# A change to a kernel

A Trainium2 kernel in Tile. Each change is traced through the code before it is run; then its result is given, and at the end why.

## The inputs

From the reference program:

~~~python
D_MODEL = 1024
BATCH = 1
SEQ = 256
DEPTH = 2
HEAD_DIM = 64
NSA_Q_HEADS = 6
NSA_KV_HEADS = 2
NSA_HPG = NSA_Q_HEADS // NSA_KV_HEADS
NSA_WIDTH = NSA_Q_HEADS * HEAD_DIM
N_BRANCH = 3
NSA_KV_COLS = N_BRANCH * 2 * NSA_KV_HEADS * HEAD_DIM
CMP_BLOCK = 32
CMP_STRIDE = 16
CMP_HIDDEN = 64
SEL_BLOCK = 64
SEL_TOP_N = 16
WINDOW = 512
FORCE_SCORE = 1.0e4
GLA_HEADS = 6
GLA_DK = 32
GLA_DV = 64
GLA_WIDTH = GLA_HEADS * GLA_DV
GLA_GATE_RANK = 16
GLA_GATE_NORM = 16.0
GLA_CHUNK = 64
POOL_WINDOWS = (2, 4, 8, 16)
POOL_GROUPS = 4
POOL_GROUP = 64
POOL_WIDTH = POOL_GROUPS * POOL_GROUP
MIX_WIDTH = NSA_WIDTH + GLA_WIDTH + POOL_WIDTH
SPLIT_SIZES = (NSA_WIDTH, NSA_KV_COLS, NSA_Q_HEADS * N_BRANCH,
               GLA_HEADS * GLA_DK, GLA_HEADS * GLA_DK, GLA_WIDTH, GLA_GATE_RANK, GLA_WIDTH,
               POOL_WIDTH)
P_IN = sum(SPLIT_SIZES)
D_FF = 4 * D_MODEL
ROPE_THETA = 500000.0
ROPE_DIM = HEAD_DIM // 4
Q_BLOCK = 128
SEL_Q_BLOCK = 32
LN_EPS = 1e-5
CONV_A = 4
def setup_inputs(seed=0):
    out = dict(first_inputs(seed))
    for name, value in second_inputs(seed + 1).items():
        if name != "x":
            out[name + "_2"] = value
    return out
def setup_inputs(seed=0):
    import zlib
    import numpy as np
    out = dict(_drawn_inputs(seed))
    spreads = {}
    factors = {'gla_b_gate': 8.0,
     'gla_norm_g': 8.0,
     'pool_scale': 8.0,
     'l0_lru_b_a_2': 39.829,
     'l0_lru_b_x_2': 8.0,
     'l0_ffn_conv_b_2': 5.399,
     'l1_ssm_conv_b_2': 7.753,
     'l1_ffn_conv_b_2': 8.0,
     'cmp_pos': 4.088}
    for name, (base, spread) in spreads.items():
        noise = np.random.default_rng([zlib.crc32(name.encode()), seed]).standard_normal(out[name].shape)
        drawn = base * np.exp(spread * noise) if base else spread * noise
        out[name] = __import__('jax').numpy.asarray(drawn.astype(out[name].dtype))
    for name, factor in factors.items():
        out[name] = (out[name] * factor).astype(out[name].dtype)
    return out
~~~

## The kernel

This version passes the check below. Parts that the changes do not touch are left out, as marked.

~~~python
from contextlib import ExitStack
import numpy as np
import concourse.bass as bass
import concourse.tile as tile
from concourse import mybir
F32 = mybir.dt.float32
F32R = mybir.dt.float32r
U32 = mybir.dt.uint32
AF = mybir.ActivationFunctionType
OP = mybir.AluOpType
AX = mybir.AxisListType
PSUM = bass.MemoryType.PSUM
L = 2
D = 1024
T1 = 256
NEG = -1.0e30
ALPHA = float(4.0 ** 0.25)
LN_EPS = 1e-5
WARM = 12
EPS = 1e-6
def _fm_chunks(w, per):
    k, m = w.shape
    n = m // (128 * per)
    a = w.reshape(k // 128, 128, n, per, 128)
    return np.ascontiguousarray(a.transpose(2, 1, 3, 0, 4)).reshape(n, 128, -1)
def _row_chunks(w, nk):
    k, m = w.shape
    a = w.reshape(k // (128 * nk), nk, 128, m)
    return np.ascontiguousarray(a.transpose(0, 2, 1, 3)).reshape(k // (128 * nk), 128, -1)
def _cols(v):
    return np.ascontiguousarray(np.asarray(v).reshape(-1, 128).T)
OFF = np.cumsum([0, 384, 768, 18, 192, 192, 384, 16, 384, 256])
# ... lines 33 to 46 left out
TM, FMC = _w_in_groups()
TMC = [len(g) for g in TM]
# ... lines 49 to 114 left out
def view(ap, off, dims):
    return bass.AP(tensor=ap.tensor, offset=ap.offset + off, ap=[list(ap.ap[0])] + [list(d) for d in dims])
def weights(a):
    def all_(name, piece=1024):
        for i in range(a[name].shape[0]):
            yield name, i, piece
# ... lines 121 to 149 left out
class Kern:
    def __init__(self, ctx, tc, a, vecs, nvec):
        self.ctx, self.tc, self.nc, self.a, self.vecs = ctx, tc, tc.nc, a, vecs
        E = ctx.enter_context
        self.const = E(tc.tile_pool(name="const", bufs=1))
        self.wraw = E(tc.tile_pool(name="wraw", bufs=3))
        self.whl = E(tc.tile_pool(name="whl", bufs=5))
        self.pp = E(tc.tile_pool(name="pp", bufs=1, space=PSUM))
        self.gi = 0
        self.nvec = nvec
        self.epst = {}
        self.order, self.raws = weights(a), []
    def tables(self, name, behind=None):
        with self.tc.issue_after(behind.ins) if behind else ExitStack():
            self.nc.scalar.preload_act_table_set(name)
    def eps(self, v):
        if v not in self.epst:
            t = self.const.tile([128, 1], F32, name=f"c{len(self.epst)}")
            self.nc.vector.memset(t, v)
            self.epst[v] = t
        return self.epst[v]
    def cload(self, name, pool=None, eng=None):
        ap = self.a[name]
        t = (pool or self.const).tile(list(ap.shape), F32, name=name)
        (eng or self.nc.sync).dma_start(t, ap)
        return t
    def v(self, name, k=0, p=128):
        o = self.vecs[name] + k
        return self.vec[0:p, o:o + 1]
    BANKS = {"mm": 2, "a": 2, "b": 1, "c": 1, "d": 2}
    GEMM = ("mm", "mm", "a", "a", "b", "c")
    def bank(self, tag="d"):
        return self.pp.tile([128, 512], F32, tag=tag, bufs=self.BANKS[tag], name=tag)
    def mbank(self):
        return self.bank("mm")
    def gbank(self):
        self.gi += 1
        return self.bank(self.GEMM[self.gi % len(self.GEMM)])
    def wchunk(self, ap, piece=1024):
        key, out = self.ready
        assert key == (ap.tensor.name, ap.offset, piece), (key, ap.tensor.name, ap.offset, piece)
        self.advance()
        return out
    def fetch(self):
        nxt = next(self.order, None)
        if nxt:
            name, i, piece = nxt
            ap = self.a[name][i]
            n = ap.shape[-1]
            raw = self.wraw.tile([128, 2048], F32, tag="raw", name="raw")
            self.dma = self.nc.sync.dma_start(raw[:, :n], ap)
            self.raws.append(((ap.tensor.name, ap.offset, piece), raw, n, piece))
    def advance(self):
# ... lines 203 to 207 left out
        for s in range(0, n, piece):
            h = self.whl.tile([128, 1024], F32R, tag="wh", name="wh")[:, :piece]
            l = self.whl.tile([128, 1024], F32R, tag="wl", name="wl")[:, :piece]
# ... lines 211 to 215 left out
    def warm(self, n, x, behind=None):
        with self.tc.issue_after(behind.ins) if behind else ExitStack():
            d = self.bank()
            for _ in range(n):
                self.nc.tensor.matmul(d[:, 0:128], lhsT=x, rhs=x, start=True, stop=True)
    def mm3(self, out, lh, ll, rh, rl, first, last, **kw):
        mm = self.nc.tensor.matmul
        mm(out, lhsT=lh, rhs=rh, start=first, stop=False, **kw)
        mm(out, lhsT=lh, rhs=rl, start=False, stop=False, **kw)
        self.pe = mm(out, lhsT=ll, rhs=rh, start=False, stop=last, **kw)
    def split(self, xh, xl, x):
        self.nc.scalar.activation(xh, x, AF.Copy)
        self.nc.vector.tensor_tensor(xl, x, xh, op=OP.subtract)
    def layernorm(self, pool, h, g, b, xh, xl, after=None, nd=7):
        nc = self.nc
        V, A = nc.vector, nc.scalar
        nt = lambda name: pool.tile([128, 272], F32, name=name, tag=name, bufs=1)[:, :256]
        z0 = nt("z0")
        csb = pool.tile([128, 272], F32R, name="c", tag="u", bufs=2)[:, :256]
        acc = pool.tile([128, 512], F32, name="acc2", tag="acc2", bufs=1)
        state = {}
        def first(k, y):
            if k == 0:
                V.scalar_tensor_tensor(z0, h[:, 0], ALPHA, y, op0=OP.mult, op1=OP.add)
                cp = self.bank()
                nc.tensor.matmul(cp[:, :256], lhsT=self.ones, rhs=z0, start=True, stop=True)
                A.activation(csb, cp[:, :256], AF.Copy, scale=1.0 / 128)
                V.tensor_tensor(h[:, 0], z0, csb, op=OP.subtract)
            else:
                V.scalar_tensor_tensor(h[:, k], h[:, k], ALPHA, y, op0=OP.mult, op1=OP.add)
        def shift(o):
            nc.tensor.matmul(o, lhsT=self.minus, rhs=csb, start=False, stop=True)
        def add(k, y):
            V.tensor_tensor(h[:, k], y, h[:, k], op=OP.add)
        def stats(k):
            sq = pool.tile([128, 272], F32, name="sq", tag="sq", bufs=3)[:, :256]
# ... lines 252 to 294 left out
    def first_block(self, h, after, late):
        with ExitStack() as c:
            E, tc = c.enter_context, self.tc
            self.c1 = E(tc.tile_pool(name="c1", bufs=1))
            xh, xl = (x[:, :, 0:256] for x in self.X)
            nc = self.nc
            z = self.c1.tile([128, 6, 128], F32, name="azero")
# ... lines 302 to 309 left out
            self.vec = self.c1.tile([128, self.nvec[0]], F32, name="vec1")
            nc.sync.dma_start(self.vec, self.a["vec1"])
            self.k1 = k
            def consts(*names):
                for n in names:
                    k[n] = self.cload(n, self.c1)
            self.minus = self.c1.tile([128, 128], F32R, name="minus")
            nc.scalar.activation(self.minus, self.ident, AF.Copy, scale=-1.0)
            self.consts = [lambda: consts("rope", "rst", "icnt"), lambda: consts("ones64", "nmask", "gmask"), late]
            self.S = self.c1.tile([64, 3, 3, 128], F32, name="S")
            nc.gpsimd.memset(self.S, 0.0)
            self.upad = self.c1.tile([128, 2, 272], F32, name="upad")
            nc.gpsimd.memset(self.upad, 0.0)
            for l in range(L):
                with ExitStack() as c2:
                    self.p1 = c2.enter_context(tc.tile_pool(name="p1", bufs=1))
                    self.w1 = c2.enter_context(tc.tile_pool(name="w1", bufs=2))
                    self.mix1(l, h, xh, xl)
                with ExitStack() as c2:
                    self.p1 = c2.enter_context(tc.tile_pool(name="p1f", bufs=1))
                    self.w1 = c2.enter_context(tc.tile_pool(name="w1f", bufs=2))
                    self.ffn1(l, h, xh, xl, after)
    def mix1(self, l, h, xh, xl):
# ... lines 333 to 335 left out
        V, A = nc.vector, nc.scalar
        sm = p1.tile([128, 64 + 64 + 256 + 192], F32, name="sml", tag="sml", bufs=1)
        (nc.scalar if l else nc.sync).dma_start(sm, a[f"sm{l}"])
        cw1 = p1.tile([128, 2, 16, 64], F32, name="cw1", tag="cw1", bufs=1)
# ... lines 340 to 342 left out
        def stage(i):
            if l == 0:
                with self.tc.issue_after(self.dma.ins):
                    self.consts[i]()
                    if i == 1:
                        cw(nc.sync)
        w2, pos, pw, wg2 = sm[:, 0:64], sm[:, 64:128], sm[:, 128:384], sm[0:16, 384:576]
        def tok(n, evac):
            C = TMC[n]
# ... lines 352 to 368 left out
        def fm(n, evac):
            (wh, wl), = self.wchunk(a[f"winf{l}"][n])
            ps = self.mbank()[:, :256]
            for k in range(8):
                s = slice(k * 128, k * 128 + 128)
                self.mm3(ps, wh[:, s], wl[:, s], xh[:, k], xl[:, k], k == 0, k == 7)
            evac(ps)
        def rope(x):
            tab = k1["rope"]
            ra = w1.tile([128, 2, 6, 16], F32, name="ra", tag="ra", bufs=1)
            rb = w1.tile([128, 2, 6, 16], F32, name="rb", tag="rb", bufs=1)
            cosb = view(tab, 0, [[32, 2], [0, 6], [1, 16]])
            sa = view(tab, 16, [[32, 2], [0, 6], [1, 8]])
            sb = view(tab, 24, [[32, 2], [0, 6], [1, 8]])
            V.tensor_tensor(ra, x[:, :, :, 0:16], cosb, op=OP.mult)
            V.tensor_tensor(rb[:, :, :, 0:8], x[:, :, :, 8:16], sa, op=OP.mult)
            V.tensor_tensor(rb[:, :, :, 8:16], x[:, :, :, 0:8], sb, op=OP.mult)
            V.tensor_tensor(x[:, :, :, 0:16], ra, rb, op=OP.add)
        def to_T(dst, src):
            for j in range(3):
                b = self.bank()
                for t in range(2):
                    tr(b[:, t * 128:t * 128 + 128], src[:, t, 2 * j:2 * j + 2].rearrange("p a b -> p (a b)"))
                A.activation(dst[:, j], b[:, :256], AF.Copy)
        mh = p1.tile([128, 8, 256], F32R, name="mh", tag="mh")
        ml = p1.tile([128, 8, 256], F32R, name="ml", tag="ml")
        qsb = p1.tile([128, 2, 6, 64], F32, name="qsb", tag="tb")
        gsb = p1.tile([128, 2, 34], F32, name="gsb", tag="gsb")
        qT = p1.tile([128, 3, 256], F32, name="qT", tag="qT")
        def ev_q(t, ps):
            A.activation(qsb[:, t].rearrange("p a b -> p (a b)"), ps[:, :384], AF.Copy)
            V.tensor_copy(gsb[:, t], ps[:, 384:418])
        tok(1, ev_q)
        stage(0)
        glT = p1.tile([16, 256], F32, name="glT", tag="glT")
# ... lines 404 to 407 left out
        gq = p1.tile([64, 3, 256], F32, name="gq", tag="gq")
        gk = p1.tile([64, 3, 256], F32, name="gk", tag="gk")
        for p in range(3):
            def ev(ps, p=p):
                A.activation(gq[:, p], ps[0:64], AF.Copy)
                A.activation(gk[:, p], ps[64:128], AF.Copy)
            fm(1 + p, ev)
        stage(1)
        G = self.gla_front(l, gq, gk, glT, wg2)
        rope(qsb)
        to_T(qT, qsb)
        sg = p1.tile([128, 2, 18], F32, name="sg", tag="sg")
# ... lines 420 to 422 left out
        pl = p1.tile([128, 2, 256], F32, name="pl", tag="pl")
        ic = k1["icnt"].rearrange("p (a b) -> p a b", a=2)
        for p in range(2):
            u = up[:, p]
            fm(7 + p, lambda ps, u=u: A.activation(u[:, 16:], ps, AF.Copy))
            s2, s4, s8 = (w1.tile([128, 512], F32, name="P", tag="P", bufs=3) for _ in range(3))
# ... lines 429 to 442 left out
            t = w1.tile([128, 256], F32, name="pm", tag="og")
# ... lines 444 to 446 left out
        ksb = p1.tile([128, 2, 6, 64], F32, name="ksb", tag="gos")
        tok(0, lambda t, ps: A.activation(ksb[:, t].rearrange("p a b -> p (a b)"), ps[:, :384], AF.Copy))
        rope(ksb)
        kT = p1.tile([128, 3, 256], F32, name="kT", tag="kT")
        to_T(kT, ksb)
        vcT = p1.tile([128, 256], F32, name="vcT", tag="vcT")
        fm(0, lambda ps: A.activation(vcT, ps, AF.Copy))
        tb = [p1.tile([128, 16, 2, 15], F32, name=f"tb{j}", tag=f"tb{j}") for j in range(2)]
# ... lines 455 to 466 left out
        hx = w1.tile([128, 30], F32, name="hx", tag="hx")
        hu = w1.tile([128, 30], F32, name="hu", tag="hu")
# ... lines 469 to 482 left out
        kc = p1.tile([128, 15], F32, name="kc", tag="kc")
        vc = p1.tile([15, 128], F32, name="vc", tag="vc")
        A.activation(kc, cb[:, 0:15], AF.Copy)
        A.activation(vc, vb[0:15, 0:128], AF.Copy)
        vsb = p1.tile([128, 2, 256], F32, name="vsb", tag="vsb")
        tok(2, lambda t, ps: A.activation(vsb[:, t], ps[:, :256], AF.Copy))
        gv = p1.tile([128, 2, 384], F32, name="gv", tag="tb")
        tok(3, lambda t, ps: A.activation(gv[:, t], ps[:, :384], AF.Copy))
        gos = p1.tile([128, 3, 256], F32, name="gos", tag="gos")
        self.gla_back(l, G, gv, gos)
        self.nsa(l, qT, kT, kc, vsb, vc, sg, mh, ml)
        big = p1.tile([128, 2048], F32, name="big", tag="cw1")
        gs = big[:, 0:768].rearrange("p (a t) -> p a t", a=3)
        for p in range(3):
            og = w1.tile([128, 256], F32, name="og", tag="og")
# ... lines 498 to 504 left out
        def last(m, o):
            add(m, o)
            stats(m)
# ... lines 508 to 524 left out
    def ffn1(self, l, h, xh, xl, after):
        nc, a, p1, w1 = self.nc, self.a, self.p1, self.w1
        V, A = nc.vector, nc.scalar
        hh = p1.tile([128, 32, 256], F32R, name="hh", tag="hh")
        hl = p1.tile([128, 32, 256], F32R, name="hl", tag="hl")
        def relu2(m, o):
            r = w1.tile([128, 256], F32, name="r", tag="r")
            v = w1.tile([128, 256], F32, name="v", tag="v")
            A.activation(r, o, AF.Relu)
            V.tensor_tensor(v, r, r, op=OP.mult)
            self.split(hh[:, m], hl[:, m], v)
# ... lines 536 to 562 left out
    def sigm_from_neg(self, out, nx):
        A = self.nc.scalar
        A.activation(out, nx, AF.Exp)
        A.activation(out, out, AF.Ln, bias=1.0)
        A.activation(out, out, AF.Exp, scale=-1.0)
    def nsa(self, l, qT, kT, kc, vsb, vc, sg, mh, ml):
# ... lines 569 to 572 left out
        for t in range(2):
            W = 128 * (t + 1)
            q = slice(t * 128, t * 128 + 128)
            P = w1.tile([128, 6, 15], F32, name="pc", tag="pc")
# ... lines 577 to 583 left out
            m = w1.tile([128, 6], F32, name="cm", tag="cm")
# ... lines 585 to 594 left out
            for g in range(2):
# ... lines 596 to 598 left out
                cT = w1.tile([15, 384], F32, name="cT", tag="cT", bufs=1)
# ... lines 600 to 602 left out
            for h in range(3):
                for g in range(2):
# ... lines 605 to 607 left out
                    P = w1.tile([128, 512], F32, name="P", tag="P", bufs=3)
                    m = w1.tile([128, 2], F32, name="m2", tag="m2", bufs=4)
                    sm = w1.tile([128, 2], F32, name="s2", tag="s2", bufs=4)
# ... lines 611 to 625 left out
                    PT = w1.tile([128, 512], F32, name="PT", tag="PT", bufs=2)
# ... lines 627 to 634 left out
    def gla_front(self, l, gq, gk, glT, wg2):
        nc, p1, w1, k1 = self.nc, self.p1, self.w1, self.k1
        mm, V, A = nc.tensor.matmul, nc.vector, nc.scalar
        x = p1.tile([64, 3, 256], F32, name="gx", tag="ta")
        y = p1.tile([64, 3, 256], F32, name="gy", tag="gy")
        e = p1.tile([64, 3, 256], F32, name="ge", tag="ge")
        kt = p1.tile([128, 2, 192], F32, name="gkt", tag="gkt")
        dc = p1.tile([64, 3, 4], F32, name="dc", tag="dc")
# ... lines 643 to 669 left out
    def gla_back(self, l, G, gv, gos):
# ... lines 671 to 673 left out
        S = self.S
# ... lines 675 to 689 left out
        for t in range(2):
# ... lines 691 to 712 left out
            sq = w1.tile([128, 3, 128], F32, name="gsq", tag="gsq", bufs=1)
# ... lines 714 to 722 left out
NF = 22
SLOPES = [float(2.0 ** (-8.0 * (i + 1) / 16)) for i in range(16)]
def prep2(i, add, vec):
# ... lines 726 to 772 left out
    vec("dtb", np.tile(g("l1_dt_bias"), 4)[:, None])
    vec("alog", np.tile(g("l1_a_log"), 4)[:, None])
# ... lines 775 to 799 left out
class Kern2(Kern):
    def run(self, out):
        nc, a, tc = self.nc, self.a, self.tc
        E = self.ctx.enter_context
        st = E(tc.tile_pool(name="st", bufs=1))
        self.nrm = E(tc.tile_pool(name="nrm", bufs=1))
        h = st.tile([128, 8, T2], F32, name="h")
        self.X = [st.tile([128, 8, T2], F32R, name=n) for n in ("xh", "xl")]
# ... lines 808 to 816 left out
        v2 = st.tile([128, self.nvec[1]], F32, name="vec2")
        def late():
            nc.sync.dma_start(h[:, :, 0:16], a["metaT"].rearrange("p (k t) -> p k t", k=8))
            nc.sync.dma_start(v2, a["vec2"])
        w = self.vecs["mix_pre_norm0"]
        after, done = self.prenorm(h, lambda k: v2[:, w + k:w + k + 1], 0)
        self.first_block(x, after, late)
        self.vec = v2
        self.yn = E(tc.tile_pool(name="p2", bufs=1)).tile([128, 8, T2], F32, name="yn")
        wv = lambda name: lambda k: self.v(name, k)
        for l in range(2):
# ... lines 828 to 830 left out
            with ExitStack() as c2:
                self.p1 = c2.enter_context(tc.tile_pool(name=f"mx{l}", bufs=1))
                self.w1 = c2.enter_context(tc.tile_pool(name=f"mw{l}", bufs=2))
# ... lines 834 to 839 left out
            with ExitStack() as c2:
                self.p1 = c2.enter_context(tc.tile_pool(name=f"ff{l}", bufs=1))
                self.w1 = c2.enter_context(tc.tile_pool(name=f"fw{l}", bufs=2))
# ... lines 843 to 848 left out
    def rms_rstd(self, sqs, n, N, warm=False):
        nc = self.nc
        st = self.bank()[:, :N]
        for i, s in enumerate(sqs):
            last = nc.tensor.matmul(st, lhsT=self.ones, rhs=s, start=i == 0, stop=i == len(sqs) - 1)
        if warm:
            self.warm(WARM, self.ones, last)
        rs = self.nrm.tile([128, T2], F32, name="rs", tag="rs", bufs=1)[:, :N]
        nc.scalar.activation(rs, st, AF.Ln, scale=1.0 / n, bias=self.eps(EPS))
        self.last = nc.scalar.activation(rs, rs, AF.Exp, scale=-0.5)
        return rs
    def sumsq(self, state, k, x, N):
        nc = self.nc
        sq = self.nrm.tile([128, T2], F32, name="sq", tag="sq", bufs=3)[:, :N]
        nc.scalar.activation(sq, x, AF.Square)
        if k == 0:
            state["a"] = sq
        elif k < 7:
            acc = state["a"] if k > 1 else self.nrm.tile([128, T2], F32, name="acc", tag="acc", bufs=1)[:, :N]
            nc.vector.tensor_tensor(acc, state["a"], sq, op=OP.add)
            state["a"] = acc
        else:
            state["s"] = [state["a"], sq]
    def prenorm(self, h, w, lo):
        nc = self.nc
        N = T2 - lo
        state = {}
        def after(k):
            x = h[:, k, lo:]
            nc.scalar.activation(self.X[0][:, k, lo:], x, AF.Copy, scale=w(k))
            nc.vector.scalar_tensor_tensor(self.X[1][:, k, lo:], x, w(k), self.X[0][:, k, lo:], op0=OP.mult, op1=OP.subtract)
            self.sumsq(state, k, x, N)
        return after, lambda: self.rms_rstd(state["s"], D, N)
    def normalized(self, h, w, rs, lo, z, ks=range(8)):
        N = T2 - lo
        for k in ks:
            u = self.nrm.tile([128, T2], F32, name="u", tag="u", bufs=2)[:, :N]
            self.nc.vector.scalar_tensor_tensor(u, h[:, k, lo:], self.v(w, k), rs, op0=OP.mult, op1=OP.mult)
            self.split(z[0][:, k, lo:], z[1][:, k, lo:], u)
    def scaled(self, o, rs):
        N = o.shape[-1]
        t = self.w1.tile([128, T2], F32, name="so", tag="so", bufs=2)[:, :N]
        self.nc.vector.tensor_tensor(t, o, rs, op=OP.mult)
        return t
    def postnorm(self, h, w, lo):
        nc = self.nc
        N = T2 - lo
        y = self.yn
        state = {}
        def feed(k, ps, first=True, last=True):
            if first:
                if last:
                    self.sumsq(state, k, ps, N)
                nc.scalar.activation(y[:, k, :N], ps, AF.Copy, scale=self.v(w, k) if last else 1.0)
            else:
                state["w"] = True
                nc.vector.tensor_tensor(y[:, k, :N], ps, y[:, k, :N], op=OP.add)
                self.sumsq(state, k, y[:, k, :N], N)
        def finish(after):
            rs = self.rms_rstd(state["s"], D, N, True)
            for k in range(8):
                if "w" in state:
                    nc.vector.scalar_tensor_tensor(y[:, k, :N], y[:, k, :N], self.v(w, k), rs, op0=OP.mult, op1=OP.mult)
                else:
                    nc.vector.tensor_tensor(y[:, k, :N], y[:, k, :N], rs, op=OP.mult)
                nc.vector.tensor_tensor(h[:, k, lo:], h[:, k, lo:], y[:, k, :N], op=OP.add)
                after(k)
        return feed, finish
    def gemm_k(self, chunks, M, x, banks):
        nk = 8 // chunks.shape[0]
        for k in range(8):
            if k % nk == 0:
                pcs = self.wchunk(chunks[k // nk], 1024 if M == 512 else M)
            per = pcs[0][0].shape[-1] // M
            wh, wl = pcs[(k % nk) // per]
            for m, ps in enumerate(banks):
                s = slice((k % per) * M + m * 128, (k % per) * M + m * 128 + 128)
                self.mm3(ps, wh[:, s], wl[:, s], x[0][:, k], x[1][:, k], k == 0, k == 7)
    def ffn2(self, l, h, rs, lo, lo2, feed):
        nc, a, p1, w1 = self.nc, self.a, self.p1, self.w1
        V, A = nc.vector, nc.scalar
        N, N2 = T2 - lo, T2 - lo2
        sh = N - N2
        X = [x[:, :, lo:] for x in self.X]
        z = [p1.tile([128, 8, T2], F32R, name=f"fz{i}") for i in range(2)]
        Z = [x[:, :, lo:] for x in z]
        self.tables("gelu_apprx_tanh_and_others", self.last)
        hh = p1.tile([128, NF, T2], F32R, name="hh2", tag="hh2")
        hl = p1.tile([128, NF, T2], F32R, name="hl2", tag="hl2")
        def conv(o, t):
            y = w1.tile([128, T2], F32, name="cv", tag="cv", bufs=4)[:, :N2]
            A.activation(y, o[:, sh:], AF.Identity, scale=self.v(f"fcw2{l}", t), bias=self.v(f"fcb{l}", t))
            for j in (1, 2):
                z = max(0, j - sh)
                if j == 1:
                    y1 = w1.tile([128, T2], F32, name="cv1", tag="cv1", bufs=2)[:, :N]
# ... lines 945 to 950 left out
        def gated(j, og, ou):
            g = conv(og, j)
            u = conv(ou, NF + j)
            self.last = A.activation(g, g, AF.Gelu_apprx_tanh)
            V.tensor_tensor(u, g, u, op=OP.mult)
            self.split(hh[:, j, :N2], hl[:, j, :N2], u)
# ... lines 957 to 960 left out
        NU = 13
# ... lines 962 to 975 left out
        for m in range(8):
            o = self.gbank()[:, :N2]
            A_ = [(p, list(range(i * 8, i * 8 + 8))) for i, p in enumerate(self.wchunk(a[f"fdna{l}"][m]))] if m % 2 == 0 else []
            if m % 2 == 0:
                bp = self.wchunk(a[f"fdnb{l}"][m // 2], 768)
            B_ = [(bp[m % 2], list(range(16, 22)))]
            if m % 2:
                A_ = [(p, list(range(i * 8, i * 8 + 8))) for i, p in enumerate(self.wchunk(a[f"fdna{l}"][m]))]
# ... lines 984 to 991 left out
    def gemm8(self, chunks, xh, xl, N, sink, bank=None):
        m = 0
        for c in range(chunks.shape[0]):
            for wh, wl in self.wchunk(chunks[c]):
                o = (bank or self.mbank)()[:, :N]
                for k in range(8):
                    s = slice(k * 128, k * 128 + 128)
                    self.mm3(o, wh[:, s], wl[:, s], xh[:, k], xl[:, k], k == 0, k == 7)
                sink(m, o)
                m += 1
    def conv4(self, y, o, pre, t):
        self.nc.scalar.activation(y, o, AF.Identity, scale=self.v(f"{pre}cw3", t), bias=self.v(f"{pre}cb", t))
        for j in (1, 2, 3):
            self.nc.vector.scalar_tensor_tensor(y[:, j:], o[:, :T2 - j], self.v(f"{pre}cw{3 - j}", t), y[:, j:],
                                                op0=OP.mult, op1=OP.add)
    def softplus(self, x, tmp):
        nc = self.nc
        V, A = nc.vector, nc.scalar
        e, w, ln = (tmp[:, i] for i in range(3))
        A.activation(e, x, AF.Abs)
        A.activation(e, e, AF.Exp, scale=-1.0)
        V.tensor_scalar(w, e, 1.0, None, op0=OP.add)
        last = A.activation(ln, w, AF.Ln)
        V.scalar_tensor_tensor(w, w, -1.0, e, op0=OP.add, op1=OP.subtract)
        V.tensor_tensor(ln, ln, w, op=OP.subtract)
        V.scalar_tensor_tensor(x, x, 0.0, ln, op0=OP.max, op1=OP.add)
        return last
    def griffin(self, h, rs, feed):
        nc, a, p1, w1 = self.nc, self.a, self.p1, self.w1
        V, A, mm = nc.vector, nc.scalar, nc.tensor.matmul
        X = self.X
        Z = [p1.tile([128, 8, T2], F32R, name=f"az{i}") for i in range(2)]
# ... lines 1024 to 1026 left out
        gt = p1.tile([128, 8, T2], F32, name="lgt")
        xc = p1.tile([128, 8, T2], F32, name="lxc", tag="lxc")
        tr = p1.tile([128, 8, T2], F32, name="ltr", tag="ltr")
        tt = p1.tile([128, 8, T2], F32, name="ltt")
# ... lines 1031 to 1038 left out
        sp = p1.tile([128, 8], F32, name="lsp")
        o = self.vecs["lam"]
        V.tensor_scalar(sp, self.vec[:, o:o + 8], -1.0, None, op0=OP.mult)
        last = self.softplus(sp, p1.tile([128, 4, 8], F32, name="lst"))
        V.tensor_scalar(sp, sp, -4.0, None, op0=OP.mult)
        hb_ = p1.tile([128, 16], F32, name="lhb")
        o = self.vecs["lba"]
        V.tensor_scalar(hb_, self.vec[:, o:o + 16], 0.5, None, op0=OP.mult)
        ns = p1.tile([128, 18], F32, name="lns")
# ... lines 1048 to 1053 left out
        def lru_gates(k):
            ti = w1.tile([128, T2], F32, name="lti", tag="ll1", bufs=3)
            for j, dst in ((0, tr[:, k]), (1, ti)):
                g = self.bank()[:, :T2]
                w = lw[:, (k * 2 + j) * 128:(k * 2 + j) * 128 + 128]
                mm(g, lhsT=w, rhs=xc[:, k], start=True, stop=True)
                A.activation(dst, g, AF.Tanh, scale=0.5, bias=hb_[:, j * 8 + k:j * 8 + k + 1])
            V.scalar_tensor_tensor(xc[:, k], ti, 1.0, xc[:, k], op0=OP.add, op1=OP.mult)
            return A.activation(tt[:, k], tr[:, k], AF.Tanh, scale=sp[:, k:k + 1], bias=sp[:, k:k + 1])
        def lru(k):
            l1 = w1.tile([128, T2], F32, name="ll1", tag="ll1", bufs=3)
            A.activation(l1, tt[:, k], AF.Ln, scale=-1.0, bias=1.0)
            A.activation(tt[:, k], tt[:, k], AF.Ln, scale=-0.5, bias=self.eps(1e-37))
            V.tensor_tensor(l1, tt[:, k], l1, op=OP.subtract)
            A.activation(l1, l1, AF.Exp, scale=0.5)
            V.tensor_tensor(l1, l1, xc[:, k], op=OP.mult)
            A.activation(tr[:, k], tr[:, k], AF.Exp, scale=sp[:, k:k + 1], bias=sp[:, k:k + 1])
            V.tensor_tensor_scan(l1, tr[:, k], l1, 0.0, op0=OP.mult, op1=OP.add)
            V.tensor_tensor(l1, l1, gt[:, k], op=OP.mult)
            self.split(X[0][:, k], X[1][:, k], l1)
        def ev_x(m, o):
            self.conv4(xc[:, m], o, "l", m)
            self.last = lru_gates(m)
        self.gemm8(a["ain"][2:6], *Z, T2, ev_x, self.gbank)
        kT = p1.tile([128, T2], F32, name="akT")
        vT = p1.tile([128, T2], F32, name="avT")
        qT = p1.tile([128, 8, T2], F32, name="aqT")
        vA = p1.tile([128, 2, 128], F32, name="avA")
        vM = p1.tile([16, 128], F32, name="avM")
        def ev_qkv(m, o):
            if m == 0:
                A.activation(kT[:, 0:128], o[:, 144:272], AF.Copy)
                A.activation(kT[:, 128:256], o[:, 16:144], AF.Copy)
                A.activation(kT[:, 256:272], o[:, 0:16], AF.Copy)
            elif m == 1:
                A.activation(vT, o, AF.Copy)
                b = self.bank()
                for j in range(2):
                    nc.tensor.transpose(b[:, j * 128:j * 128 + 128], vT[:, 16 + 128 * j:144 + 128 * j], self.ident)
                nc.tensor.transpose(b[0:16, 256:384], vT[:, 0:16], self.ident)
                A.activation(vA.rearrange("p a b -> p (a b)"), b[:, 0:256], AF.Copy)
                A.activation(vM, b[0:16, 256:384], AF.Copy)
            else:
                A.activation(qT[:, m - 2], o, AF.Copy, scale=slope[:, 18 + m - 2:19 + m - 2])
        for c in range(5):
            self.gemm8(a["ain"][6 + c:7 + c], *Z, T2, lambda m, o: ev_qkv(2 * c + m, o), self.gbank if c < 3 else None)
            with self.tc.issue_after(self.last.ins):
                if c == 1:
                    self.tables("natural_log_exp_and_others")
                for k in range(2 * c - 2, 2 * c) if c else ():
                    lru(k)
        yb = [p1.tile([128, 8, T2], F32R, name=f"yb{i}", tag=t) for i, t in enumerate(("lxc", "ltr"))]
        qM = p1.tile([128, 8, 16], F32, name="aqM")
        V.tensor_copy(qM, qT[:, :, 0:16])
        def softmax(P, m, hs, nsk, scales):
            n = P.shape[1]
            V.tensor_tensor(m[:, 0, :n], m[:, 0, :n], hs, op=OP.mult)
            V.tensor_tensor(m[:, 0, :n], m[:, 0, :n], nsk, op=OP.min)
            V.tensor_tensor(m[:, 1, :n], m[:, 0, :n], nsk, op=OP.subtract)
            A.activation(m[:, 1, :n], m[:, 1, :n], AF.Exp)
            for i in range(n):
                A.activation(P[:, i], P[:, i], AF.Exp, scale=scales[i], bias=m[:, 0, i:i + 1],
                             accum_out=m[:, 2, i:i + 1])
            V.tensor_tensor(m[:, 2, :n], m[:, 2, :n], m[:, 1, :n], op=OP.add)
            V.reciprocal(m[:, 2, :n], m[:, 2, :n])
        def scores(P, sc, b, m):
            V.tensor_tensor_reduce(P, sc, b, scale=-0.125, scalar=3.0e38, op0=OP.add, op1=OP.min, accum_out=m)
        def attend(blk, kv, hb):
            W = 272 if blk else 144
            k0 = 0 if blk else 128
            q0 = 16 + 128 * blk
            bt = bias[:, 144:416] if blk else bias[:, 0:144]
            kp = slice(kv * 64, kv * 64 + 64)
            P = w1.tile([128, 4, T2], F32, name="aP", tag="aP")[:, :, :W]
            m = w1.tile([128, 3, 4], F32, name="am", tag="am")
            h0 = kv * 8 + hb * 4
            for i in range(4):
                sc = self.bank("a")
                mm(sc[:, :W], lhsT=qT[kp, hb * 4 + i, q0:q0 + 128], rhs=kT[kp, k0:272], start=True, stop=True)
                scores(P[:, i], sc[:, :W], bt, m[:, 0, i:i + 1])
            softmax(P, m, slope[:, h0:h0 + 4], ns[:, h0:h0 + 4], [-s for s in SLOPES[h0:h0 + 4]])
            nb = 2 if blk else 1
            for i in range(4):
                V.tensor_scalar(P[:, i], P[:, i], m[:, 2, i:i + 1], None, op0=OP.mult)
            PT = w1.tile([128, 4, 2, 128], F32, name="aPT", tag="aPT", bufs=1)
            PM = w1.tile([16, 512], F32, name="aPM", tag="aPM")
            pm = self.bank()
            for i in range(4):
                nc.tensor.transpose(pm[0:16, i * 128:i * 128 + 128], P[:, i, 128 * nb:128 * nb + 16], self.ident)
            A.activation(PM, pm[0:16], AF.Copy)
            per = 2 if blk else 4
            for i0 in range(0, 4, per):
                pt = self.bank("b")
                for i in range(per):
                    for j in range(nb):
                        c = (i * nb + j) * 128
                        nc.tensor.transpose(pt[:, c:c + 128], P[:, i0 + i, j * 128:j * 128 + 128], self.ident)
                A.activation(PT[:, i0:i0 + per, 0:nb],
                             pt.rearrange("p (a b c) -> p a b c", a=per, b=nb), AF.Copy)
            o = self.bank("c")
            mm(o[kp], lhsT=vM[:, kp], rhs=PM, start=True, stop=False, skip_group_check=True)
            for i in range(4):
                for j in range(nb):
                    vv = vA[:, (1 - j) if blk else 0, kp]
                    mm(o[kp, i * 128:i * 128 + 128], lhsT=vv, rhs=PT[:, i, j], start=False, stop=j == nb - 1,
                       skip_group_check=True)
            ov = o[kp].rearrange("p (a t) -> p a t", a=4)
            s = slice(hb * 4, hb * 4 + 4)
            self.split(yb[0][kp, s, q0:q0 + 128], yb[1][kp, s, q0:q0 + 128], ov)
        def attend_meta(kv):
            kp = slice(kv * 64, kv * 64 + 64)
            sc = self.bank("a")
            mm(sc[:, 0:16], lhsT=qM[kp].rearrange("p a b -> p (a b)"), rhs=kT[kp, 256:272], start=True, stop=True)
            P = w1.tile([128, 1, 16], F32, name="aPq", tag="aPq")
            m = w1.tile([128, 3, 4], F32, name="am", tag="am")
            scores(P[:, 0], sc[:, 0:16], bias[:, 416:432], m[:, 0, 0:1])
            softmax(P, m, slope[:, 16 + kv:17 + kv], ns[:, 16 + kv:17 + kv], [slope[:, 26 + kv:27 + kv]])
            V.tensor_scalar(P[:, 0], P[:, 0], m[:, 2, 0:1], None, op0=OP.mult)
            pt = self.bank("b")
            nc.tensor.transpose(pt[0:16, 0:128], P[:, 0], self.ident)
            PM = w1.tile([16, 512], F32, name="aPM", tag="aPM")
            A.activation(PM[:, 0:128], pt[0:16, 0:128], AF.Copy)
            o = self.bank("c")
            mm(o[kp, 0:128], lhsT=vM[:, kp], rhs=PM[:, 0:128], start=True, stop=True)
            ov = o[kp, 0:128].rearrange("p (a t) -> p a t", a=8)
            self.split(yb[0][kp, :, 0:16], yb[1][kp, :, 0:16], ov)
        with self.tc.issue_after(self.last.ins):
            for hb in range(2):
                for blk in (1, 0):
                    for kv in range(2):
                        attend(blk, kv, hb)
            for kv in range(2):
                attend_meta(kv)
        self.gemm8(a["aouta"], *X, T2, lambda m, o: feed(m, o, True, False))
        self.gemm8(a["aoutb"], *yb, T2, lambda m, o: feed(m, o, False, True))
    def mamba(self, h, rs, feed):
        nc, a, p1, w1 = self.nc, self.a, self.p1, self.w1
        V, A, mm, tr = nc.vector, nc.scalar, nc.tensor.matmul, nc.tensor.transpose
        X = self.X
        Z = [p1.tile([128, 8, T2], F32R, name=f"sz{i}") for i in range(2)]
        lo = 14
        cut = lambda z: [x[:, :, lo:] for x in z]
        dram = self.ctx.enter_context(self.tc.tile_pool(name="scr", bufs=1, space=bass.MemoryType.DRAM))
        tri = self.cload("stri", p1)
        rst = self.cload("srst", p1)
        mh = [X, Z]
        g0 = [self.bank(t)[:, :T2] for t in ("b", "a", "a", "c", "mm")]
        self.gemm_k(a["bina"], 640, X, g0)
        na = p1.tile([128, 1], F32, name="sna")
        A.activation(na, self.v("alog"), AF.Exp)
        V.tensor_scalar(na, na, -1.0, None, op0=OP.mult)
        dt = p1.tile([128, T2], F32, name="sdt")
        V.tensor_tensor(dt, g0[0], rs, op=OP.mult)
        A.activation(dt, dt, AF.Identity, bias=self.v("dtb"))
        self.last = self.softplus(dt, w1.tile([128, 4, T2], F32, name="sst_", tag="scsb"))
        da = p1.tile([128, T2], F32, name="sda")
        cs = p1.tile([128, T2], F32, name="scs")
        V.tensor_scalar(da, dt, na, None, op0=OP.mult)
        V.tensor_tensor_scan(cs, rst, da, 0.0, op0=OP.mult, op1=OP.add)
        csd = dram.tile([32, T2], F32, name="csd")
        nc.sync.dma_start(csd, cs[0:32])
        lc = p1.tile([32, 2], F32, name="slc")
        V.tensor_copy(lc, view(cs[0:32], 15, [[128, 2]]))
        lcd = dram.tile([32, 2], F32, name="lcd")
        nc.sync.dma_start(lcd, lc)
        V.tensor_copy(cs[32:64], dt[32:64])
        cT = p1.tile([128, 2, 64], F32, name="scT")
        c0 = p1.tile([16, 64], F32, name="sc0")
        b = self.bank("b")
        for c in range(2):
            tr(b[:, c * 64:c * 64 + 64], cs[0:64, 16 + 128 * c:144 + 128 * c], self.ident[0:64, 0:64])
        tr(b[0:16, 128:192], cs[0:64, 0:16], self.ident[0:64, 0:64])
        A.activation(cT.rearrange("p a b -> p (a b)"), b[:, 0:128], AF.Copy)
        A.activation(c0, b[0:16, 128:192], AF.Copy)
        bc = lambda h, n, p, inner: bass.AP(tensor=csd.tensor, offset=csd.offset + h * T2, ap=[[0, p]] + inner)
        last = p1.tile([128, 32, 2], F32, name="slast")
        nc.sync.dma_start(last.rearrange("p a b -> p (a b)"), bass.AP(tensor=lcd.tensor, offset=lcd.offset, ap=[[0, 128], [1, 64]]))
        w0 = p1.tile([16, 32], F32, name="sw0")
        wc = p1.tile([128, 32], F32, name="swc")
        dec = p1.tile([128, 32], F32, name="sdec")
        V.tensor_tensor(w0, last[0:16, :, 0], c0[:, 0:32], op=OP.subtract)
        V.tensor_tensor(wc, last[:, :, 1], cT[:, 0, 0:32], op=OP.subtract)
        def conv_silu(dst, o, t):
            y = w1.tile([128, T2], F32, name="scv", tag="scv", bufs=3)
            self.conv4(y, o, "s", t)
            silu(dst, y)
        def silu(dst, x):
            with self.tc.issue_after(self.last.ins):
                self.silus.append(A.activation(dst, x, AF.Silu))
        ssqs = [p1.tile([128, 4, T2], F32, name=f"sssq{i}") for i in range(2)]
        yall = [self.yn, p1.tile([128, 8, T2], F32, name="syb")]
        def mdbank():
            self.gi += 1
            return self.bank("mm" if self.gi % 2 else "d")
        def ends():
            A.activation(w0, w0, AF.Exp)
            A.activation(wc, wc, AF.Exp)
            A.activation(dec, last[:, :, 1], AF.Exp)
            V.tensor_tensor(w0, w0, c0[:, 32:64], op=OP.mult)
            V.tensor_tensor(wc, wc, cT[:, 0, 32:64], op=OP.mult)
        def decays(g):
            csb = w1.tile([128, 4, T2], F32, name="scsb", tag="scsb")
            nc.sync.dma_start(csb, bc(4 * g, 4, 128, [[1, 4 * T2]]))
            e2 = w1.tile([128, 2, T2], F32, name="se2", tag="se2")
            for e in range(2):
                nc.sync.dma_start(e2[e * 64:e * 64 + 64], bc(4 * g + e, 2, 64, [[2 * T2, 2], [1, T2]]))
            with self.tc.issue_after(self.last.ins if g == 1 else self.silus[-1].ins):
                if g != 1:
                    self.tables("natural_log_exp_and_others")
                if g == 5:
                    rstd(0)
                if g == 0:
                    ends()
                A.activation(e2, e2, AF.Exp)
                W = w1.tile([128, 2, 4, 128], F32, name="sW", tag="sW")
                W0 = w1.tile([16, 4, 16], F32, name="sW0", tag="sW0")
                for c in range(2):
                    for i in range(4):
                        A.activation(W[:, c, i], csb[:, i, 16 + 128 * c:144 + 128 * c], AF.Relu, scale=-1.0,
                                     bias=cT[:, c, 4 * g + i:4 * g + i + 1])
                V.tensor_tensor(W0, csb[0:16, :, 0:16], view(c0, 4 * g, [[1, 4], [0, 16]]), op=OP.subtract)
                V.tensor_scalar(W0, W0, 0.0, None, op0=OP.min)
                A.activation(W, W, AF.Exp, scale=-1.0)
                self.last = A.activation(W0, W0, AF.Exp)
            if g:
                self.tables("silu_and_others", self.last)
            self.decay.append((W, W0, e2))
        NORM = range(4, 12)
        def group(g):
            u = X if g < 2 else Z
            yb = yall[g // 4][:, (g % 4) * 2:(g % 4) * 2 + 2]
            B = w1.tile([128, T2], F32, name="sB", tag="sB")
            C = w1.tile([128, T2], F32, name="sC", tag="sC")
            x = w1.tile([128, 2, T2], F32, name="sx", tag="sx")
            zz = w1.tile([128, 2, T2], F32, name="szz", tag="szz")
            def sink(m, o):
                if g < 2:
                    o = self.scaled(o, rs[:, T2 - o.shape[-1]:])
                if m == 0:
                    conv_silu(B, o, 16 + g)
                elif m == 1:
                    conv_silu(C, o, 24 + g)
                elif m < 4:
                    conv_silu(x[:, m - 2], o, 2 * g + m - 2)
                else:
                    silu(zz[:, m - 4, lo:], o)
                if g * 6 + m in NORM:
                    self.normalized(h, "mix_pre_norm1", rs, 0, Z, (NORM.index(g * 6 + m),))
                step(6 * g + m)
            if g > 1:
                decays(g)
            if g:
                self.gemm8(a["bin"][3 * g - 2:3 * g], *u, T2, sink, mdbank)
                self.gemm8(a["bin"][3 * g:3 * g + 1], *cut(u), T2 - lo, lambda m, o: sink(4 + m, o), mdbank)
            else:
                for m in range(4):
                    sink(m, g0[m + 1])
                self.gemm8(a["bin"][0:1], *cut(u), T2 - lo, lambda m, o: sink(4 + m, o), mdbank)
                decays(0)
                decays(1)
            stages = ssd(g, B, C, x, zz, yb, *self.decay.pop(0))
            for n in STEPS:
                slots.setdefault(6 * g + 6 + n, []).append(stages)
        STEPS = (0, 1, 3, 4, 5)
        slots = {}
        def step(n):
            with self.tc.issue_after(self.pe.ins):
                for stages in slots.get(n, ()):
                    next(stages, None)
        def ssd(g, B, C, x, zz, yb, W, W0, e2):
            cb = self.bank("b")
            for c in range(2):
                s = slice(16 + 128 * c, 144 + 128 * c)
                mm(cb[:, c * 128:c * 128 + 128], lhsT=B[:, s], rhs=C[:, s], start=True, stop=True)
            mm(cb[0:16, 256:272], lhsT=B[:, 0:16], rhs=C[:, 0:16], start=True, stop=True)
            cm = w1.tile([128, 272], F32, name="scm", tag="scm", bufs=1)
            V.tensor_tensor(cm[:, 0:256].rearrange("p (c l) -> p c l", c=2), cb[:, 0:256].rearrange("p (c l) -> p c l", c=2),
                            view(tri, 0, [[0, 2], [1, 128]]), op=OP.mult)
            V.tensor_tensor(cm[0:16, 256:272], cb[0:16, 256:272], tri[0:16, 0:16], op=OP.mult)
            V.tensor_tensor(W, W, view(cm, 0, [[128, 2], [0, 4], [1, 128]]), op=OP.mult)
            V.tensor_tensor(W0, W0, view(cm[0:16], 256, [[0, 4], [1, 16]]), op=OP.mult)
            yield
            xt = self.bank("a")
            for c in range(2):
                for j in range(2):
                    tr(xt[:, c * 256 + j * 128:c * 256 + j * 128 + 128], x[:, j, 16 + 128 * c:144 + 128 * c], self.ident)
            xd = w1.tile([128, 2, 4, 64], F32, name="sxd", tag="sxd")
            xw = w1.tile([128, 4, 64], F32, name="sxw", tag="sxw")
            x4 = xt.rearrange("p (c h d) -> p c h d", c=2, h=4)
            V.tensor_tensor(xd, x4, view(cT, 32 + 4 * g, [[64, 2], [1, 4], [0, 64]]), op=OP.mult)
            V.tensor_tensor(xw, x4[:, 0], view(wc, 4 * g, [[1, 4], [0, 64]]), op=OP.mult)
            xt0 = self.bank("a")
            for j in range(2):
                tr(xt0[0:16, j * 128:j * 128 + 128], x[:, j, 0:16], self.ident)
            tr(xt0[0:16, 256:384], B[:, 0:16], self.ident)
            tr(xt0[:, 384:512], B[:, 16:144], self.ident)
            xd0 = w1.tile([16, 4, 64], F32, name="sxd0", tag="sxd0", bufs=1)
            xw0 = w1.tile([16, 4, 64], F32, name="sxw0", tag="sxw0", bufs=1)
            x04 = xt0[0:16, 0:256].rearrange("p (h d) -> p h d", h=4)
            V.tensor_tensor(xd0, x04, view(c0, 32 + 4 * g, [[1, 4], [0, 64]]), op=OP.mult)
            V.tensor_tensor(xw0, x04, view(w0, 4 * g, [[1, 4], [0, 64]]), op=OP.mult)
            bt = w1.tile([128, 256], F32, name="sbt", tag="sbt", bufs=1)
            A.activation(bt[0:16, 0:128], xt0[0:16, 256:384], AF.Copy)
            A.activation(bt[:, 128:256], xt0[:, 384:512], AF.Copy)
            yield
            st = self.bank("c")
            pv = w1.tile([128, 2, 4, 64], F32, name="spv", tag="spv")
            mm(st[:, 0:256], lhsT=bt[0:16, 0:128], rhs=xw0.rearrange("p h d -> p (h d)"), start=True, stop=True)
            mm(st[:, 256:512], lhsT=bt[:, 128:256], rhs=xw.rearrange("p h d -> p (h d)"), start=True, stop=True)
            s4 = st.rearrange("p (c h d) -> p c h d", c=2, h=4)
            A.activation(pv[:, 0], s4[:, 0], AF.Copy)
            V.tensor_tensor(pv[:, 1], pv[:, 0], view(dec, 4 * g, [[1, 4], [0, 64]]), op=OP.mult)
            V.tensor_tensor(pv[:, 1], pv[:, 1], s4[:, 1], op=OP.add)
            yield
            yo = self.bank("a")
            for q in range(2):
                for c in range(2):
                    mm(yo[:, q * 256 + c * 128:q * 256 + c * 128 + 128],
                       lhsT=pv[:, c, 2 * q:2 * q + 2].rearrange("p h d -> p (h d)"),
                       rhs=C[:, 16 + 128 * c:144 + 128 * c], start=True, stop=True)
            yd = self.bank("a")
            for q in range(2):
                for c in range(2):
                    for e in range(2):
                        mm(yd[e * 64:e * 64 + 64, q * 256 + c * 128:q * 256 + c * 128 + 128],
                           lhsT=xd[:, c, 2 * q + e], rhs=W[:, c, 2 * q + e], start=True, stop=True)
            y0 = self.bank("c")
            for q in range(2):
                for e in range(2):
                    mm(y0[e * 64:e * 64 + 64, q * 16:q * 16 + 16], lhsT=xd0[:, 2 * q + e], rhs=W0[:, 2 * q + e],
                       start=True, stop=True)
            A.activation(yb[:, :, 0:16], y0[:, 0:32].rearrange("p (q l) -> p q l", q=2), AF.Copy)
            v2 = lambda t: t.rearrange("p (q l) -> p q l", q=2)
            V.tensor_tensor(yb[:, :, 16:], v2(yo), e2[:, :, 16:], op=OP.mult)
            V.tensor_tensor(yb[:, :, 16:], yb[:, :, 16:], v2(yd), op=OP.add)
            for j in range(2):
                V.scalar_tensor_tensor(yb[:, j, lo:], x[:, j, lo:], self.v("dsk", 2 * g + j), yb[:, j, lo:],
                                       op0=OP.mult, op1=OP.add)
            V.tensor_tensor(yb[:, :, lo:], yb[:, :, lo:], zz[:, :, lo:], op=OP.mult)
            sq = [self.nrm.tile([128, T2], F32, name="sq", tag="sq", bufs=3) for _ in range(2)]
            for j in range(2):
                A.activation(sq[j][:, lo:], yb[:, j, lo:], AF.Square)
            yield
            ss = self.bank("b")[:, lo:T2]
            for j in range(2):
                mm(ss, lhsT=self.ones, rhs=sq[j][:, lo:], start=j == 0, stop=j == 1)
            A.activation(ssqs[g // 4][:, g % 4, lo:], ss, AF.Copy)
        def rstd(half):
            ssq = ssqs[half][:, :, lo:]
            A.activation(ssq, ssq, AF.Ln, scale=1.0 / 256, bias=self.eps(EPS))
            A.activation(ssq, ssq, AF.Exp, scale=-0.5)
        def normed(half, k):
            y = yall[half][:, k, lo:]
            V.scalar_tensor_tensor(y, y, self.v("gnorm", half * 8 + k), ssqs[half][:, k // 2, lo:], op0=OP.mult, op1=OP.mult)
            self.split(*(x[:, k, lo:] for x in mh[half]), y)
        def outa(m, o):
            feed(m, o, True, False)
            step(48 + m)
            if m == STEPS[-1]:
                self.tables("natural_log_exp_and_others", self.silus[-1])
                rstd(1)
                for k in range(8):
                    normed(1, k)
        self.silus, self.decay = [], []
        self.tables("silu_and_others", self.last)
        for g in range(8):
            group(g)
            if g > 4:
                for k in ((0, 1), (2, 3, 4), (5, 6, 7))[g - 5]:
                    normed(0, k)
        self.gemm8(a["bouta"], *cut(mh[0]), T2 - lo, outa)
        self.gemm8(a["boutb"], *cut(mh[1]), T2 - lo, lambda m, o: feed(m, o, False, True))
def _pack(i):
    arrays, vecs, nvec = {}, {}, []
    def add(name, v):
        arrays[name] = np.ascontiguousarray(v, dtype=np.float32)
    for prep, consts, name in ((prep1, consts1, "vec1"), (prep2, consts2, "vec2")):
        parts, n = [], [0]
        def vec(name, v):
            vecs[name] = n[0]
            parts.append(np.asarray(v))
            n[0] += v.shape[1]
        prep(i, add, vec)
        consts(add)
        add(name, np.concatenate(parts, 1))
        nvec.append(n[0])
    return arrays, vecs, nvec
def body(ctx, tc, a, vecs, nvec, out):
    nc = tc.nc
    Kern2(ctx, tc, a, vecs, nvec).run(out)
def kernel(**inputs):
    import concourse.bacc as bacc
    from concourse.bass_utils import run_bass_kernel_spmd
    inputs = {k: np.asarray(v) for k, v in inputs.items()}
    arrays, vecs, nvec = _pack(inputs)
    nc = bacc.Bacc("TRN2", target_bir_lowering=False, num_devices=1)
    a = {k: nc.dram_tensor(k, v.shape, F32, kind="ExternalInput").ap() for k, v in arrays.items()}
    out = nc.dram_tensor("out", (8, 128, T1), F32, kind="ExternalOutput").ap()
    with tile.TileContext(nc) as tc, ExitStack() as ctx:
        body(ctx, tc, a, vecs, nvec, out)
    r = run_bass_kernel_spmd(nc, [arrays], core_ids=[0])
    o = r.results[0]["out"]
    return np.ascontiguousarray(o.transpose(2, 0, 1)).reshape(1, T1, D)
~~~

## The check

Each version is built for the chip and then run in the instruction-level simulator with its race detector on. The run must end, and the outputs must be finite and agree with the reference within bounds. A version can fail by a data race, a semaphore race, a deadlock, NaN or inf, wrong values, a read of memory that it has not written, or a refusal by the build. The simulator fills memory that was never written with NaN and refuses most reads of bytes that still belong to an earlier tile. Tile gives a tile its slot at its first write; tiles of one tag take their slots in the order in which the code first writes them, while other ready work may be reordered; a deadlock over slots is found when the kernel is built. The race detector takes semaphore waits and drains, with what follows from them, as order. Queue order serves between TensorE's matmuls and transposes, except in the row-tile case below; on another engine it does not order a compute instruction's write after an earlier compute instruction's read, whatever the distance. It also counts as data races, when nothing orders them, two engines on one PSUM bank and 32-partition quadrant, reads included; two matmuls from different row tiles of one tiling mode into one bank and quadrant; and two Pool instructions in which different Q7 cores both read or both write the same 16 partitions, the cores being counted from each operand's start partition. A wait on an engine's compute instruction covers its earlier compute instructions. Most reads of SBUF or PSUM bytes last written under another tensor's name are refused, padding included.

## Change 1, to the kernel above

~~~diff
--- before.py
+++ after.py
@@ -1260,7 +1260,7 @@
             with self.tc.issue_after(self.last.ins if g == 1 else self.silus[-1].ins):
                 if g != 1:
                     self.tables("natural_log_exp_and_others")
-                if g == 5:
+                if g == 6:
                     rstd(0)
                 if g == 0:
                     ends()
@@ -1418,8 +1418,8 @@
         self.tables("silu_and_others", self.last)
         for g in range(8):
             group(g)
-            if g > 4:
-                for k in ((0, 1), (2, 3, 4), (5, 6, 7))[g - 5]:
+            if g > 5:
+                for k in range(4 * g - 24, 4 * g - 20):
                     normed(0, k)
         self.gemm8(a["bouta"], *cut(mh[0]), T2 - lo, outa)
         self.gemm8(a["boutb"], *cut(mh[1]), T2 - lo, lambda m, o: feed(m, o, False, True))
~~~

### Trace

1. The diff, in order.
 - Hunk 1, in `decays`: `rstd(0)` moves from the call with `g == 5` to the call with `g == 6`. It touches `ssqs[0]`, the ACT queue and the activation table set.
 - Hunk 2, after `group(g)`: `normed(0, k)` now follows groups 6 and 7 only, with `k in range(4 * g - 24, 4 * g - 20)`. It touches `yall[0]` (which is `self.yn`), `ssqs[0]`, and `mh[0]` (which is `X`). No tile, tag, shape or DMA changes.

2. Coverage of k. g = 6 gives range(0, 4), which is 0, 1, 2, 3. g = 7 gives range(4, 8), which is 4, 5, 6, 7. Groups 0 to 5 give none. Every k is normalised once. The old tuples also covered 0 to 7 once, so no block of `X` is left stale and none of `yn` is scaled twice.

3. Is `rstd(0)` still traced, exactly once? `group` calls `decays(g)` for every g above 1, and group 0 calls `decays(0)` and `decays(1)`. So `decays(6)` runs once, at the head of group 6, before the gemm. The first `normed(0, 0)` follows group 6, so it reads finished values, not raw sums.

4. Are the four slices of `ssqs[0]` written before that? Group g's stages go to `slots` 6g + 6 + n with n in 0, 1, 3, 4, 5. Group 0 takes steps 6, 7, 9, 10, 11. Group 3 takes 24, 25, 27, 28, 29. The fifth resumption executes `A.activation(ssqs[g // 4][:, g % 4, lo:], ss, AF.Copy)`, so group 3 writes its slice at step 29, the sink m = 5 of group 4. `decays(6)` is traced after step 35. Group 4's sum goes at step 35 into `ssqs[1]`, another tile. `rstd` reads only `[:, :, lo:]`, the columns that were written.

5. Does `yall[0]` hold the full y by then? Groups 0 to 3 write it in their fourth stage, at the latest at step 28. Groups 4 to 7 write `syb`. Could `feed` write `self.yn` too early? `feed(m, o, True, False)` first comes inside `outa`, after all of group 7 and its `normed` calls, and Tile orders it after their reads of the same columns. It writes `y[:, k, :N]` while `normed(0, k)` used column block k, a tracked overlap. This closes.

6. Who else uses `X` in the longer interval? `u = X if g < 2 else Z`, so its last matmul reads are in group 1. The `split` calls write `X[:, k, lo:]` after group 6 or 7. The next reader is `gemm8(a["bouta"], *cut(mh[0]), ...)`, with exactly `lo:` columns and k 0 to 7. `normed(1, k)` writes `Z` within `outa`, after group 7's gemm has been traced. No new reader sits between.

7. Activation tables. Are Ln and Exp of `rstd(0)` under the right set? In `decays(6)`, `g != 1` holds, so `self.tables("natural_log_exp_and_others")` precedes it, in a block issued after `self.silus[-1]`. The silu load follows `self.last`, the Exp on `W0`. That load has no printed edge to `rstd(0)`, but at g = 6 its `ssqs[0]` input is six steps older than at g = 5, so its Ln is ready earlier relative to the block. The Trainium skill's ScalarE page says copy is in every set, so the `AF.Copy` in `split` is indifferent to the active set.

8. Can the edges form a cycle? `rstd(0)` waits on a silu of group 5 and on sums from step 29, all earlier in the trace. `normed(0, 4..7)` waits on `rstd(0)` and on y from steps up to 28. The `bouta` matmuls wait on `normed`. Group 7's stages at steps 48 to 53 come after matmuls of `bouta` through `issue_after(self.pe.ins)`, and nothing in `normed(0, k)` needs those stages. Every edge points backward, and `normed` takes no pool slot.

9. Operands. `normed` has SBUF inputs only, all starting at partition 0, with a [128, 1] scalar from `self.v("gnorm", k)`; k reaches 7 as before. No PSUM bank is added. In-place writes of y are elementwise on the same address. Same-engine and cross-engine dependences go through tiles Tile tracks.

10. The omitted parts of `run` are not changed, and the verdict does not lean on them. Weighing: no fault was found. The riskiest access is `normed(0, 4..7)` filling `X` just before `bouta` reads it; the calls stand ahead of `self.gemm8(a["bouta"], *cut(mh[0]), ...)`, so the matmuls wait for them. The forecast is a pass, probably with a later start of the output gemm.

Verdict before the run: it passes the check (chance of passing: 95 in 100).

### Result

The version passed the check.

## Why change 1 passed

A near version read memory that it had not written, or went out of bounds:

~~~text
RuntimeError: Attempt to read data for sbuf tensor sssq0_12807 (id: 1513) accessed memory that's potentially conflicting with
  - hh2_10060 (line 936, 
~~~

From that version to this one:

~~~diff
--- before.py
+++ after.py
@@ -1261,5 +1261,5 @@
                 if g != 1:
                     self.tables("natural_log_exp_and_others")
-                if g == 5:
+                if g == 6:
                     rstd(0)
                 if g == 0:
@@ -1315,5 +1315,5 @@
             for n in STEPS:
                 slots.setdefault(6 * g + 6 + n, []).append(stages)
-        STEPS = (0, 1, 3, 4, 7)
+        STEPS = (0, 1, 3, 4, 5)
         slots = {}
         def step(n):
@@ -1419,6 +1419,6 @@
         for g in range(8):
             group(g)
-            if g > 4:
-                for k in ((0, 1), (2, 3, 4), (5, 6, 7))[g - 5]:
+            if g > 5:
+                for k in range(4 * g - 24, 4 * g - 20):
                     normed(0, k)
         self.gemm8(a["bouta"], *cut(mh[0]), T2 - lo, outa)
~~~

The place most easily broken is `rstd(0)`, which runs Ln in place over all four slices of `ssqs[0]`. Each slice is first written by the last stage of `ssd`, `A.activation(ssqs[g // 4][:, g % 4, lo:], ss, AF.Copy)`. With `STEPS = (0, 1, 3, 4, 5)`, group 3 reaches that stage at step 18 + 6 + 5 = 29, in group 4. `decays(6)` is traced after step 35, so all four slices are written, and tracing order gives Tile the dependency.

The near version has `STEPS = (0, 1, 3, 4, 7)` with `if g == 5:`. Group 3's last stage then falls at step 18 + 6 + 7 = 31, inside group 5, while `decays(5)` is traced before step 30. Slice 3 is unwritten and holds bytes of `hh2`. The message names this read: `sssq0` against `hh2_10060`.

Either edit alone would order this read: step 29 also precedes `decays(5)`, and step 31 precedes `decays(6)` (the first pairing is the kernel before change 1, which passes; no run of the second is shown). The `normed(0, k)` calls start after group 6, so they stay behind `rstd(0)`. The deciding rule, that a slice must be written earlier in the traced code than its read, rests on the code and the message.

On a chip. No chip run of this version is shown, and a pass in the simulator leaves that open.

The trace in hindsight. The forecast was right. Step 4 decided it: step 29 for group 3 and `decays(6)` after step 35 both recount correctly, and five segments of `ssd` match five entries of `STEPS`. Step 7 ends on a guess: "ready earlier relative to the block" does not order `rstd(0)` before the later silu load. The Trainium skill's ScalarE page says a pass of the compiler back end puts a load before every activation that needs one, which closes the doubt on wrong tables better. Step 10 named the `bouta` read of `X` as riskiest, though the order that the near version broke is the one step 4 counted. The pass settles, for the checker, the doubts about a cycle and unwritten reads.

To carry over. When a change moves a reduction over several slices, or the step table that schedules their producers, compute the step of the last producer and check that it is traced before the reader.
